# A change to a kernel

A Trainium2 kernel in Tile. Each change is traced through the code before it is run; then its result is given, and at the end why.

## The inputs

From the reference program:

~~~python
D_MODEL = 1024
BATCH = 1
SEQ = 256
DEPTH = 2
HEAD_DIM = 64
A_Q_HEADS = 8
A_KV_HEADS = 2
A_GROUP = A_Q_HEADS // A_KV_HEADS
WINDOW = 128
BLOCK = 128
ROPE_THETA = 500000.0
ROPE_DIM = HEAD_DIM // 4
A_WIDTH = A_Q_HEADS * HEAD_DIM
KV_WIDTH = A_KV_HEADS * HEAD_DIM
B_GROUPS = 8
B_GROUP_DIM = 64
B_WIDTH = B_GROUPS * B_GROUP_DIM
CHUNK = 128
EVEN_IN_WIDTH = A_WIDTH + 2 * KV_WIDTH + 2 * B_WIDTH
EVEN_MIX_WIDTH = A_WIDTH + B_WIDTH
POOL_WINDOWS = (2, 4, 8, 16)
POOL_GROUPS = len(POOL_WINDOWS)
POOL_WIDTH = D_MODEL
POOL_GROUP_DIM = POOL_WIDTH // POOL_GROUPS
MEM_LEN = 256
X_HEADS = 4
X_HEAD_DIM = D_MODEL // X_HEADS
N_EXPERTS = 16
N_EXPERT_GROUPS = 4
EXPERTS_PER_GROUP = N_EXPERTS // N_EXPERT_GROUPS
TOP_K = 2
D_EXPERT = D_MODEL // 2
ALPHA = (2.0 * DEPTH) ** 0.25
BETA = (8.0 * DEPTH) ** -0.25
LN_EPS = 1e-5
GRID_W = 64
CTX_LEN = 256
N_MIXERS = 3
Q_BLOCK = 128
ROPE_BASE = 10000.0
NORM_EPS = 1e-6
DIFF_DH = 64
DIFF_HEADS = D_MODEL // (2 * DIFF_DH)
def setup_inputs(seed=0):
    out = dict(first_inputs(seed))
    for name, value in second_inputs(seed + 1).items():
        if name != "x":
            out[name + "_2"] = value
    return out
def setup_inputs(seed=0):
    import zlib
    import numpy as np
    out = dict(_drawn_inputs(seed))
    spreads = {}
    factors = {'l0_sinks': 8.0,
     'l0_sgu_ln_b': 5.392,
     'ada_b_2': 3.25,
     'norm1_g_2': 8.0,
     'norm2_g_2': 6.848,
     'diff_q_norm_2': 8.0,
     'diff_k_norm_2': 8.0,
     'diff_lambda_q1_2': 64.0,
     'diff_lambda_k1_2': 64.0,
     'diff_lambda_q2_2': 8.0,
     'diff_lambda_k2_2': 8.0,
     'diff_subln_2': 8.0,
     'gqa_q_norm_2': 8.0,
     'gqa_k_norm_2': 8.0}
    for name, (base, spread) in spreads.items():
        noise = np.random.default_rng([zlib.crc32(name.encode()), seed]).standard_normal(out[name].shape)
        drawn = base * np.exp(spread * noise) if base else spread * noise
        out[name] = jnp.asarray(drawn.astype(out[name].dtype))
    for name, factor in factors.items():
        out[name] = (out[name] * factor).astype(out[name].dtype)
    return out
~~~

## The kernel

This version passes the check below. Parts that the changes do not touch are left out, as marked.

~~~python
import math
from contextlib import ExitStack
import numpy as np
import concourse.bass as bass
import concourse.tile as tile
from concourse import mybir
F32 = mybir.dt.float32
F32R = mybir.dt.float32r
I32 = mybir.dt.int32
AF = mybir.ActivationFunctionType
OP = mybir.AluOpType
AX = mybir.AxisListType.X
# ... lines 13 to 85 left out
def prepare(inputs):
# ... lines 87 to 107 left out
    for idx in range(5):
        l, i = divmod(idx, 3)
        for s, nm in enumerate("gb"):
            prm[:, P_LN + 16 * idx + 8 * s:P_LN + 16 * idx + 8 * s + 8] = _cols(f[f"l{l}_ln{i + 1}_{nm}"])
# ... lines 112 to 166 left out
def build(nc, tc, A, out):
    order = []
    for plan in (True, False):
        null = _Null()
        with ExitStack() as ctx:
            if plan:
                _build(null, null, null, null, ctx, order, True)
            else:
                ctx.enter_context(tc.manual_schedule())
                _build(nc, tc, A, out, ctx, order, False)
def _build(nc, tc, A, out, ctx, order, plan):
# ... lines 178 to 191 left out
    def mm(shape, nm="mm", tag="A"):
# ... lines 193 to 201 left out
        return wp.tile([128, 2048], F32, tag="raw", name="raw", bufs=3)
# ... lines 203 to 208 left out
            hi = wp.tile([128, 1024], F32R, tag="wh", name="wh", bufs=6)
# ... lines 210 to 213 left out
    class Stream:
        used, split, loaded, limit, lo, age, whole = 0, 0, 0, 2, (V, V), 0, 2
        spare = {"w": 0, "big": 0, "x": 0, "q": 0, "raw": 3}
        def room(self):
# ... lines 218 to 220 left out
            if self.loaded < len(order) and order[self.loaded][0][:-1] not in ("gate", "up", "down"):
                n["w"] = 0
            return next((k for k in n if n[k] > 0), None)
        def load(self, upto):
            while not plan and self.loaded < min(upto, len(order)):
                kind = self.room()
                if kind is None:
                    break
                name, j, _ = order[self.loaded]
                self.loaded += 1
                src = A[name][j]
                if kind in "xqw":
                    raw = [xt_("spare") if kind == "x" else q4([128, 1024], F32, "spare") if kind == "q" else
                           wp.tile([128, 1024], F32, tag=("wh", "wl")[h], name="spare", bufs=6) for h in range(2)]
                    for h in range(2):
                        nc.sync.dma_start(raw[h], src[:, 1024 * h:1024 * h + 1024])
                else:
                    raw = big([128, 2048], F32, "spare") if kind == "big" else rawt()
                    nc.sync.dma_start(raw, src)
                    raw = raw[:, :1024], raw[:, 1024:]
                self.raws.append([raw, kind, 0])
        def fill(self, upto):
            while not plan and self.split < min(upto, len(order)):
                self.load(self.split + 1)
                r, kind, _ = self.raws.pop(0)
                whole = order[self.split][2]
# ... lines 247 to 250 left out
        def get(self, name, j, raw=False):
            if plan:
                order.append((name, j, raw))
                n = _Null()
                return (n, n) if raw else [(n, n), (n, n)]
            assert order[self.used] == (name, j, raw)
            self.fill(self.used + 1)
            self.used += 1
            if raw:
                self.held.pop(0)
            return self.ready.pop(0)
        def ahead(self, n=2):
# ... lines 263 to 265 left out
            while not plan and self.split < len(order):
                ready = [o[2] for o in order[self.used:self.split]]
                raw = order[self.split][2]
# ... lines 269 to 273 left out
            self.load(len(order))
    W = Stream()
    W.ready, W.raws, W.held = [], [], []
    def mm3(ps, sh, sl, mh, ml, start, stop_):
        T.matmul(ps, sh, mh, start=start, stop=False)
        T.matmul(ps, sh, ml, start=False, stop=False)
        T.matmul(ps, sl, mh, start=False, stop=stop_)
    def rsqrt(v, n, nm, V=V):
# ... lines 282 to 284 left out
        for _ in range(3):
# ... lines 286 to 305 left out
    def tm_w(name, js, xh, xl, T_=2, tag="A", ahead=2, mid=None):
# ... lines 307 to 315 left out
        ps = mm([128, 2, 256], nm)
# ... lines 317 to 327 left out
    def ln_gb(idx, nm):
        gb = big([128, 2, 1024], F32, nm + "gb")
        G.dma_start(gb, A["lngb"][idx].to_broadcast([128, 2048]).rearrange("p (a b) -> p a b", a=2))
# ... lines 331 to 347 left out
    def ln_T(idx, tt, t, dst):
        for kq in range(2):
            p = tp([128, 4, 128], tag="tp" if t == 0 else "B")
# ... lines 351 to 362 left out
    def add_ln(idx, x_old, wname, xh, xl, nm, before, between, after, mid=None):
        gb = ln_gb(idx, nm)
        tt = big([128, 2, 1024], F32, nm + "tt")
        st = [sm(16, nm + "st") for _ in range(2)]
# ... lines 367 to 380 left out
    def ln_acc(tt, st, x_old, t, nh, ps, mid=None):
# ... lines 382 to 386 left out
    def ln_first(tt, st, x_old, wname, xh, xl, mid=None):
# ... lines 388 to 390 left out
        pss = [mm([128, 512], f"{wname}n{t}", "B") for t in range(2)]
# ... lines 392 to 394 left out
    def add_ln_router(l, x_old, wname, xh, xl, nm):
        gb = ln_gb(3 * l + 1, nm)
        tt = big([128, 2, 1024], F32, nm + "tt")
        st = [sm(16, nm + "st") for _ in range(2)]
# ... lines 399 to 408 left out
        def turned(t, kq):
            split(th[:, 4 * kq:4 * kq + 4, t * 128:t * 128 + 128], tl[:, 4 * kq:4 * kq + 4, t * 128:t * 128 + 128],
                  ps_T.pop((t, kq)))
# ... lines 412 to 443 left out
        pl = mm([128, 2, 32], "logit", "B")
# ... lines 445 to 464 left out
    def ada_half(l, j, r, tag):
        w = W.get(f"ada{l}", 2 * j + r, True)
        if r == 0:
            ada_rows.append(mm([128, 512], "ada", tag))
        ps = ada_rows[0]
        for i in range(4):
            T.matmul(ps[32 * i:32 * i + 32], csil[:, 4 * r + i], w[i // 2][:, 512 * (i % 2):512 * (i % 2) + 512],
                     start=r == 0, stop=r == 1)
        if r == 0:
            return
        ada_rows.pop()
        row = s2([128, 512], F32, "adar")
        S.copy(row, ps)
        def finish():
            p = mm([128, 4, 128], "adat", tag)
            for b in range(4):
                T.transpose(p[:, b], row[:, b * 128:b * 128 + 128], ident)
            k0 = 4 * (j % 2)
            c = P_ADAB + 48 * l + 4 * j
            d = ada[l][:, j // 2, :, k0:k0 + 4]
            V.tensor_reduce(d, p.rearrange("p b (g c) -> p c b g", g=4)[:, :2], axis=AX, op=OP.add)
            V.tensor_tensor(d, d, prm[:, None, c:c + 4].to_broadcast([128, 2, 4]), op=OP.add)
            if j % 6 == 3:
                ada_gain(l, j // 6)
            if j % 6 == 5:
                ada_ends.insert(0, lambda: ada_gate(l, j // 6, tag))
        ada_ends.append(finish)
# ... lines 492 to 507 left out
    ada_todo = [(l, j, r) for l in range(2) for j in range(12) for r in range(2)]
    ada_ends = []
    def ada_go(n=1, tag="A"):
        for _ in range(n):
            ada_step()
            if ada_todo:
                ada_half(*ada_todo.pop(0), tag)
                W.load(len(order))
    def ada_step():
        if ada_ends:
            ada_ends.pop(0)()
    def ada_end():
        while ada_ends:
            ada_ends.pop(0)()
    def load_mem(E=V, H=None):
        h, l = big([128, 8, 256], F32R, "memTh"), big([128, 8, 256], F32R, "memTl")
        raw = W.get("memT", 0, True)
# ... lines 525 to 533 left out
    else:
        W.used = W.split = W.loaded = 1
        rx, rwk = rawt(), rawt()
        wkv = [(wp.tile([128, 1024], F32R, tag="wh", name="wh", bufs=6),
                wp.tile([128, 1024], F32R, tag="wl", name="wl", bufs=6)) for _ in range(2)]
        rxv = rx.rearrange("p (k c) -> p k c", k=8)
        for q in range(4):
            c = slice(512 * q, 512 * q + 512)
            nc.sync.dma_start(rx[:, c], A["xT"][:, c])
            nc.sync.dma_start(rwk[:, c], A["w_in0"][0][:, c])
# ... lines 544 to 548 left out
    pkv = [mm([128, 256], f"pkv{t}", "B") for t in range(2)]
    tm_half(pkv, (0, 1), fmt(xh), fmt(xl), wkv, 0, 8, 256)
    W.load(2)
    nc.sync.dma_start(posi, A["pos"])
    nc.sync.dma_start(cst, A["cst"])
# ... lines 554 to 583 left out
    nc.sync.dma_start(msk, A["msk"])
    nc.sync.dma_start(prm, A["prm"])
    nc.sync.dma_start(rows, A["rows"][:, :R_LAM].to_broadcast([128, R_LAM]))
# ... lines 587 to 605 left out
    nc.sync.dma_start(wg, A["sguwT"].rearrange("p (g t) -> p g t", g=8))
    rw = s2([128, 128], F32, "rwraw")
    nc.sync.dma_start(rw, A["router"])
# ... lines 609 to 622 left out
    for t in range(2):
        W_ = (1 + t) * 128
        Sc = big([128, 8, 256], F32, "Sc")
        for hp in range(4):
            ps = mm([128, 2, 256], "sc", "B")
# ... lines 628 to 651 left out
    W.limit = 0
# ... lines 653 to 665 left out
    def router_affine():
        for l in range(2):
            ps = mm([128, 32], "raff", "B")
# ... lines 669 to 676 left out
    W.limit = 2
# ... lines 678 to 684 left out
        ps = fm_chunk(f"xk{l}", j, memh, meml, "memk")
# ... lines 686 to 713 left out
    def values0(u):
        t, kh, kc = units[u]
        if kc == 0:
            po0[t, kh] = mm([128, 4, 128], "a0", "B")
# ... lines 718 to 750 left out
    nc.sync.dma_start(sg_gb, A["sguln"].to_broadcast([128, 1024]).rearrange("p (a b) -> p a b", a=2))
# ... lines 752 to 758 left out
    for t in range(2):
        nc.sync.dma_start(x[t], A["x"][t])
# ... lines 761 to 769 left out
    pmx = [mm([128, 4, 2, 64], "pmx", "B") for _ in range(2)]
# ... lines 771 to 785 left out
                T.transpose(p[:, i], uf[:, i * 128:(i + 1) * 128], ident)
            d = (slice(None), slice(4, 8), slice(t * 128, t * 128 + 128))
            split(mh[d], ml[d], p)
    V.memset(csil, 0.0)
    S.activation(csil[:, :, :2], prm[:, P_C:P_C + 16].rearrange("p (k c) -> p k c", c=2), AF.Silu)
    def cross(l, x, xh, xl, kT, vm, mid):
        qT = big([128, 8, 256], F32, "xqT")
        for j in range(4):
            ps = fm_chunk(f"xq{l}", j, xh, xl, "xq")
            S.copy(qT[:, 2 * j:2 * j + 2], ps)
            if j % 2:
                ada_go()
        PT = big([128, 2, 4, 256], F32, "xPT")
        Ps = {}
        for t in range(2):
            ts_ = slice(t * 128, t * 128 + 128)
            mx, sums = sm(4, "xmx"), sm(4, "xsum")
            for hp in range(2):
                ps = mm([128, 2, 256], "xs", "B")
                for i in range(2):
                    for kc in range(2):
                        T.matmul(ps[:, i], qT[:, 4 * hp + 2 * i + kc, ts_], kT[:, 4 * hp + 2 * i + kc],
                                 start=kc == 0, stop=kc == 1)
                V.tensor_reduce(mx[:, 2 * hp:2 * hp + 2], ps, axis=AX, op=OP.max)
                V.tensor_scalar_mul(mx[:, 2 * hp:2 * hp + 2], mx[:, 2 * hp:2 * hp + 2], -1.0 / 16)
                P = Ps[t, hp] = s2([128, 2, 256], F32, "xP")
                for i in range(2):
                    h = 2 * hp + i
                    S.activation(P[:, i], ps[:, i], AF.Exp, bias=mx[:, h:h + 1], scale=1.0 / 16,
                                 accum_out=sums[:, h:h + 1])
                V.reciprocal(sums[:, 2 * hp:2 * hp + 2], sums[:, 2 * hp:2 * hp + 2])
                for i in range(2):
                    V.tensor_scalar_mul(P[:, i], P[:, i], sums[:, 2 * hp + i:2 * hp + i + 1])
        for _ in mid:
            pass
        for t in range(2):
            ts_ = slice(t * 128, t * 128 + 128)
            for hp in range(2):
                p = tp([128, 2, 2, 128])
                for mc in range(2):
                    for i in range(2):
                        T.transpose(p[:, mc, i], Ps[t, hp][:, i, mc * 128:mc * 128 + 128], ident)
                for mc in range(2):
                    (S.copy if mc else V.tensor_copy)(PT[:, mc, 2 * hp:2 * hp + 2, ts_], p[:, mc])
        W.ahead()
        oh, ol = big([128, 8, 256], F32R, "xoh"), big([128, 8, 256], F32R, "xol")
        for h in range(4):
            ps = mm([128, 2, 256], "xo", "B")
            for i in range(2):
                j = 2 * h + i
                for mc in range(2):
                    T.matmul(ps[:, i], vm[:, mc, j * 128:j * 128 + 128], PT[:, mc, h], start=mc == 0, stop=mc == 1)
            split(oh[:, 2 * h:2 * h + 2], ol[:, 2 * h:2 * h + 2], ps)
        return add_ln_router(l, x, f"xo{l}", fmt(oh), fmt(ol), f"ln2_{l}")
    def exp_exact(e, d, n):
        kf, r, p, sc = (sm(n, "ex" + c) for c in "krps")
        V.tensor_scalar(kf, d, 1.44269504088896341, 12582912.0, op0=OP.mult, op1=OP.add)
        V.tensor_scalar_add(kf, kf, -12582912.0)
        V.scalar_tensor_tensor(r, kf, -0.693359375, d, op0=OP.mult, op1=OP.add)
        V.scalar_tensor_tensor(r, kf, 2.12194440e-4, r, op0=OP.mult, op1=OP.add)
        V.tensor_scalar_mul(p, r, 1.9875691500e-4)
        for c in (1.3981999507e-3, 8.3334519073e-3, 4.1665795894e-2, 1.6666665459e-1, 5.0000001201e-1, 1.0):
            V.scalar_tensor_tensor(p, p, c, r, op0=OP.add, op1=OP.mult)
        V.tensor_scalar(sc.bitcast(I32), kf, 127.0, 8388608.0, op0=OP.add, op1=OP.mult)
        V.scalar_tensor_tensor(e, p, 1.0, sc, op0=OP.add, op1=OP.mult)
    def gather(l, k, ps, zh, zl, P, dst):
        ks = slice(k * 128, k * 128 + 128)
        for i, z in enumerate((zh, zl)):
            for t in range(2):
                T.matmul(ps, z[:, t, ks], P[:, t], start=i + t == 0, stop=i + t == 2)
        c = P_LN + 16 * (3 * l + 1) + k
        S.activation(dst, ps, AF.Identity, scale=prm[:, c:c + 1], bias=prm[:, c + 8:c + 9])
    def route(l, x):
        tt, zh, zl, lg, low, affine = x
        W.spare.update(w=5, x=2, big=2, q=2)
        W.whole = 16
        r3 = lambda a: a.rearrange("p (t e) -> p t e", t=2)
        g4 = lambda a: a.rearrange("p (a e) -> p a e", e=4)
        b16 = lambda a: a[:, :, None].to_broadcast([128, 2, 16])
        mx, d, e, sc, bi = sm(2, "rmx"), sm(32, "rd"), sm(32, "re"), sm(32, "rsc"), sm(32, "rbi")
# ... lines 866 to 879 stand in the diff
        tri4 = cst[:, C_TRI4:C_TRI4 + 16].rearrange("p (a b) -> p a b", a=4)[:, None].to_broadcast([128, 8, 4, 4])
        V.tensor_tensor(gt, b_o, b_s, op=OP.is_gt)
        V.tensor_tensor(eq, b_o, b_s, op=OP.is_equal)
        V.tensor_tensor(eq, eq, tri4, op=OP.mult)
        V.tensor_tensor(gt, gt, eq, op=OP.add)
        rank, sel, bs, gs = sm(32, "rank"), sm(32, "sel"), sm(32, "bs"), sm(8, "gs")
        V.tensor_reduce(g4(rank), gt, axis=AX, op=OP.add)
        V.tensor_scalar(sel, rank, 2.0, None, op0=OP.is_lt)
        V.tensor_tensor(bs, bi, sel, op=OP.mult)
        V.tensor_reduce(gs, g4(bs), axis=AX, op=OP.add)
        gm, ge, gsel = sm(2, "gm"), sm(8, "ge"), sm(8, "gsel", F32R)
        gs2, ge2, gsel2 = (a.rearrange("p (t g) -> p t g", t=2) for a in (gs, ge, gsel))
        b4 = lambda a: a[:, :, None].to_broadcast([128, 2, 4])
        V.tensor_reduce(gm, gs2, axis=AX, op=OP.max)
        for t in range(2):
            V.scalar_tensor_tensor(ge2[:, t], gs2[:, t], gm[:, t:t + 1], cst[:, C_DESC:C_DESC + 4],
                                   op0=OP.is_equal, op1=OP.mult)
        V.tensor_reduce(gm, ge2, axis=AX, op=OP.max)
        V.tensor_tensor(gsel2, ge2, b4(gm), op=OP.is_equal)
        W.limit = 0
        esel = sm(32, "esel", F32R)
        V.tensor_tensor(g4(esel), g4(sel), gsel.bitcast(F32)[:, :, None].to_broadcast([128, 8, 4]), op=OP.mult)
        pos = mm([128, 32], "pos", "B")
        tri, one = trio[:, 0], trio[:, 1]
        low()
        T.matmul(pos[:, :16], tri, esel[:, :16], start=True, stop=True)
        T.matmul(pos[:, 16:], one, esel[:, :16], start=True, stop=False)
        T.matmul(pos[:, 16:], tri, esel[:, 16:], start=False, stop=True)
        tot = mm([128, 16], "tot", "A")
        for t in range(2):
            T.matmul(tot, one, esel[:, 16 * t:16 * t + 16], start=t == 0, stop=t == 1)
        eself = esel.bitcast(F32)
        ofi, ofint = sm(1, "ofi"), cp.tile([128, 1], I32, name=f"ofint{l}")
        V.tensor_reduce(ofi, tot, axis=AX, op=OP.max)
        V.tensor_scalar(ofint, ofi, SLOTS + 0.5, None, op0=OP.is_gt)
        pm = sm(32, "posm")
        V.scalar_tensor_tensor(pm, pos, 1.0, eself, op0=OP.add, op1=OP.mult)
        Pm = [q4([128, 2, 512], F32R, "Pm") for _ in range(2)]
        def listed(h):
            for t in range(2):
                e0 = 16 * t + 8 * h
                V.tensor_tensor(Pm[h][:, t].rearrange("p (e s) -> p e s", e=8),
                                iota[:, None, :SLOTS].to_broadcast([128, 8, SLOTS]),
                                pm[:, e0:e0 + 8][:, :, None].to_broadcast([128, 8, SLOTS]), op=OP.is_equal)
        listed(0)
        comb, cd = sm(32, "comb"), sm(2, "cd")
        V.tensor_tensor(comb, sc, eself, op=OP.mult)
        V.tensor_reduce(cd, r3(comb), axis=AX, op=OP.add)
        V.reciprocal(cd, cd)
        V.tensor_tensor(r3(comb), r3(comb), b16(cd), op=OP.mult)
        listed(1)
        xg = [[big([128, 4, 512], F32, "xg") for _ in range(2)], []]
        def gather_half(h, ks, tags="AB"):
            if not xg[h]:
                xg[h] += [big([128, 4, 512], F32, "xg") for _ in range(2)]
            for k in ks:
                gather(l, k, mm([128, 512], "gat", tags[k % 2]), zh, zl, Pm[h], xg[h][k // 4][:, k % 4])
        W.limit = 2
        W.load(len(order))
        return xg, gather_half, Pm, comb, tt, affine, lambda: overflow(l, ofint, pm, comb, tt, zh, zl)
    def hidden_T(hm):
        p = tp([128, 4, 128])
        for i in range(4):
            T.transpose(p[:, i], hm[:, i * 128:(i + 1) * 128], ident)
        hT = s2([128, 4, 128], F32, "hT")
        S.copy(hT, p)
        return hT
    def gated(pg, pu, cgc):
        sg, hm = s2([128, 512], F32, "sg"), s2([128, 512], F32, "hm")
        S.activation(sg, pg, AF.Silu)
        V.scalar_tensor_tensor(hm, pu, cgc, sg, op0=OP.mult, op1=OP.mult)
        return hm
    def out_split(po):
        oh, ol = q4([128, 1024], F32R, "oh"), q4([128, 1024], F32R, "ol")
        for nh in range(2):
            c = slice(nh * 512, nh * 512 + 512)
            split(oh[:, c], ol[:, c], po[nh])
        return oh, ol
    def scatter(oh, ol, lhs, tt, t, tags=("tp", "B")):
        for nh in range(2):
# ... lines 960 to 964 left out
    def overflow(l, ofint, pm, comb, tt, zh, zl):
# ... lines 966 to 968 left out
        with tc.If(v0 > 0):
            both, P2, PT2 = s2([128, 16, 4], F32, "both"), s2([128, 2, 128], F32R, "P2"), s2([128, 2, 128], F32R, "PT2")
            x2, h2 = big([128, 2, 1024], F32, "x2"), big([128, 3, 512], F32, "h2")
            o2 = [q4([128, 1024], F32R, "o2") for _ in range(2)]
            ps = [mm([128, 512], "pg"), mm([128, 512], "pu")] + [mm([128, 512], f"po{nh}", "B") for nh in range(2)]
# ... lines 974 to 984 left out
    def beyond(l, pair, half, px, first, tt, zh, zl, P2, PT2, x2, o2, h2, ps, p, ps_, cg2):
# ... lines 986 to 997 left out
        def chunk(nm, c):
            G.dma_start(w, A[f"{nm}{l}"][bass.ds(pair, 1), c, :, 1024 * half:1024 * half + 1024]
# ... lines 1000 to 1008 left out
        V.scalar_tensor_tensor(hm, ps[1], cg2, sg, op0=OP.mult, op1=OP.mult)
# ... lines 1010 to 1025 left out
    def moe(l, x, hooks):
# ... lines 1027 to 1030 left out
        def first(p, nm, feed=None):
            ps = mm([128, 512], "p" + nm[0])
            h, b = divmod(p, 4)
            for c in range(4):
# ... lines 1035 to 1042 left out
                W.load(len(order))
            return ps
        def down(p, hT):
            po = [mm([128, 512], f"po{nh}", "B") for nh in range(2)]
            for k in range(4):
# ... lines 1048 to 1052 left out
                W.load(len(order))
# ... lines 1054 to 1056 left out
        def gains(h):
            pc = mm([128, 64], "pc", "B")
# ... lines 1059 to 1072 left out
        for p in range(9):
# ... lines 1074 to 1085 left out
            else:
                hT[p - 1] = hidden_T(hm.pop(p - 1))
# ... lines 1088 to 1109 left out
            if p:
                o[p - 1] = down(p - 1, hT.pop(p - 1))
# ... lines 1112 to 1115 left out
    W.spare.update(x=1, q=1)
    W.whole, W.lo = 4, (V, G)
    x = cross(0, x, xh, xl, kT, vm, mem_v(0, 1, vm))
    def late_mem():
# ... lines 1120 to 1123 left out
        for j in range(4):
            mem_k(1, j, kT)
            if j % 2:
                ada_go()
# ... lines 1128 to 1130 left out
    W.whole = 4
# ... lines 1132 to 1144 left out
    W.spare.update(x=1, q=1)
    W.ahead()
    band = big([128, 2, 4, 256], F32R, "band")
    G.dma_start(band.rearrange("p a b c -> p (a b c)"), A["band"].bitcast(F32R))
    invc = q4([128, 4, 256], F32, "invc")
    G.dma_start(invc, A["invc"].rearrange("p (g t) -> p g t", g=4))
    hh, hl = big([128, 2, 1024], F32R, "h1h"), big([128, 2, 1024], F32R, "h1l")
    for nh in range(2):
# ... lines 1153 to 1156 left out
        ada_go()
# ... lines 1158 to 1163 left out
        ps = mm([128, 2, 256], "pool", "AB"[g % 2])
# ... lines 1165 to 1178 left out
    ada_go()
# ... lines 1180 to 1182 left out
        ps = mm([128, 2, 256], "mapd")
# ... lines 1184 to 1195 left out
    ada_go()
# ... lines 1197 to 1200 left out
    W.spare.update(x=1, q=1)
# ... lines 1202 to 1204 left out
    def hT_tiles(nm):
        return [[big([128, 4, 512], F32R, nm + str(i)) for i in range(2)] for _ in range(2)]
# ... lines 1207 to 1225 left out
    def rms_T(*args):
        for _ in rms_steps(*args):
# ... lines 1228 to 1264 left out
    def rope_tables(name, dh, off, E=V):
        n = dh // 4
        raw = s2([128, 2, 2, dh], F32, "rtraw")
        G.dma_start(raw.rearrange("p a b c -> p (a b c)"), A[name])
        gains = s2([128, 2, dh], F32, "gains")
        G.dma_start(gains.rearrange("p a b -> p (a b)"), A["rows"][:, off:off + 2 * dh].to_broadcast([128, 2 * dh]))
# ... lines 1271 to 1295 left out
    def residual(ps, t, nh, gate, ss=None, E=V):
# ... lines 1297 to 1305 left out
    def lambda_():
        lt, ls = s2([128, 2, 64], F32, "lt"), sm(2, "ls")
        lr = s2([128, 4, 64], F32, "lr4")
        G.dma_start(lr, A["rows"][:, R_LAM:R_LAM + 256].to_broadcast([128, 256]).rearrange("p (a b) -> p a b", b=64))
# ... lines 1310 to 1315 left out
    class Quarter:
# ... lines 1317 to 1320 left out
                lo = [wp.tile([128, 1024], F32R, tag=t, name=t, bufs=6) for t in ("wh", "wl")]
# ... lines 1322 to 1328 left out
        def half(self, part, xc, t, last):
# ... lines 1330 to 1342 left out
            if t == 1:
                self.scale(1)
                self.end(part, xc, self.ps.pop((part, xc)))
# ... lines 1346 to 1367 left out
        def turn(self, age=0):
            self.scale(2 * age)
            while self.todo and self.todo[0][0] >= age * (1 + self.todo[0][1]):
                _, part, xc, qs, _ = self.todo.pop(0)
# ... lines 1372 to 1384 left out
    class Unit:
# ... lines 1386 to 1389 left out
        def scores(self):
# ... lines 1391 to 1394 left out
            pss = [mm([128, 512], "dsc", "B")[:, :n] for _ in range(2)]
# ... lines 1396 to 1403 left out
        def exps(self):
            n, (pss, mx, rq) = 128 * self.nk, self.pend
            self.P = []
            for m in range(2):
                P = s2([128, 512], F32, "dP")
# ... lines 1409 to 1425 left out
        def values(self):
# ... lines 1427 to 1431 left out
                T.matmul(po[:, self.ti], self.P[1][:, kc * 128:(kc + 1) * 128],
                         self.Q.v[:, self.k0 + kc, self.h * 128:self.h * 128 + 128],
                         start=kc == 0, stop=kc == self.nk - 1)
            if self.ti == 1:
                g = self.finish(self.po.pop(key), self.rs.pop(key))
                next(g)
                self.os.append(g)
        def finish(self, po, rs):
            b4 = lambda a: a[:, :, None].to_broadcast([128, 4, 128])
            os_, sq, ss = q4([128, 4, 128], F32, "os"), s2([128, 4, 128], F32, "osq"), sm(4, "oss")
            V.tensor_tensor(os_, po, b4(rs), op=OP.mult)
            S.activation(sq, os_, AF.Square)
            yield
            V.tensor_reduce(ss, sq, axis=AX, op=OP.add)
            G.tensor_scalar(ss, ss, 1.0 / 128, RMS_EPS, op0=OP.mult, op1=OP.add)
            r = rsqrt(ss, 4, "or", G)
            yield
            V.tensor_tensor(os_, os_, b4(r), op=OP.mult)
            yield
            p = tp([128, 4, 128])
            for t in range(4):
                T.transpose(p[:, t], os_[:, t], ident)
            if self.Q.qd not in oTs:
                oTs[self.Q.qd] = big([128, 2, 2, 512], F32R, "oT")
            pf, oT = p.rearrange("p t c -> p (t c)"), oTs[self.Q.qd]
            S.activation(oT[:, self.h, 0], pf, AF.Copy, scale=sub8)
            V.scalar_tensor_tensor(oT[:, self.h, 1], pf, sub8, oT[:, self.h, 0].bitcast(F32),
                                   op0=OP.mult, op1=OP.subtract)
    def out_step():
        for g in list(Unit.os):
            if next(g, 0) == 0:
                Unit.os.remove(g)
    def swiglu(l, xcs, hT, fills, end, hooks={}):
        nt = 2 * len(xcs)
        n = 128 * nt
        tiles = order4[-nt:]
        hid, pend = {}, []
        raws = iter(range(11))
        def next_half():
            if not pend:
                pend.extend(W.get(f"dn{l}", next(raws)))
            return pend.pop(0)
        def products(ps, hi, lo, cs):
            for k in range(8):
                c = slice(k * 128, k * 128 + 128)
                h_, l_ = (h[k // 4][:, k % 4, cs] for h in hT)
                T.matmul(ps[:, cs], hi[:, c], h_, start=k == 0, stop=False)
                T.matmul(ps[:, cs], hi[:, c], l_, start=False, stop=False)
                T.matmul(ps[:, cs], lo[:, c], h_, start=False, stop=k == 7)
        def chunk(j, first=None):
            w = W.get(f"gu{l}", j)
            pss = [mm([128, 512], "fg"), mm([128, 512], "fu")]
            if first is None:
                for ps, (hi, lo) in zip(pss, w):
                    products(ps, hi, lo, slice(0, n))
            else:
                for ps, (hi, lo) in zip(pss, w):
                    products(ps, hi, lo, slice(256, 512))
                first()
                for ps, (hi, lo) in zip(pss, w):
                    products(ps, hi, lo, slice(0, 256))
            W.ahead()
            sg = s2([128, 512], F32, "fsg")
            S.activation(sg[:, :n], pss[0][:, :n], AF.Silu)
            V.tensor_tensor(sg[:, :n], pss[1][:, :n], sg[:, :n], op=OP.mult)
            hd = hid[j] = q4([128, 2, 512], F32R, "hid")
            split(hd[:, 0, :n], hd[:, 1, :n], sg[:, :n])
        def down_half(ps, t, j, half, i0, i1):
            hi, lo = half
            ts_ = slice(t * 128, t * 128 + 128)
            for i in range(2):
                c = slice(i * 512, i * 512 + 512)
                mm3(ps, hid[j + i][:, 0, ts_], hid[j + i][:, 1, ts_], hi[:, c], lo[:, c],
                    i == 0 and i0, i == 1 and i1)
        chunk(0, fills)
        ada_step()
        chunk(1)
        ada_end()
        gate = {xc: gate_row(l, 1, xc) for xc in xcs}
        k0 = 0
# ... lines 1512 to 1519 stand in the diff
                    for i in range(nk // 2):
                        h = next_half()
                        for t in tiles:
                            down_half(pss[t], t, k0 + 2 * i, h, i == 0, i == nk // 2 - 1)
                        W.ahead(2)
                    for t in tiles:
                        residual(pss[t], t, nh, gate)
            k0 += nk
        hs = [[next_half() for _ in range(nk // 2)] for _ in range(2)]
        k0 -= nk
        last = [(0, 0), (1, 0), (0, 1), (1, 1)]
        if len(xcs) > 1:
            last = [(2, 0), (2, 1), (3, 0), (3, 1)] + last
        for n, (t, nh) in enumerate(last):
            if n in hooks:
                hooks[n]()
            W.ahead(1)
            ps = mm([128, 512], "fd", "AB"[n % 2])
            for i, h in enumerate(hs[nh]):
                down_half(ps, t, k0 + 2 * i, h, i == 0, i == nk // 2 - 1)
            end(ps, t, nh, gate)
    hT = Lh = Ll = None
    Qs, oTs = [], {}
    def context_rows():
        W.spare["x"] = 1
        lambda_()
        for t in range(2):
            xs4[2 + t] = xt_(f"c{t}")
            G.dma_start(xs4[2 + t], A["ctx"][t])
    def context_start():
        nonlocal hT, Lh, Ll, tabs
        ss = ss_tile("ssc")
        rope = rope_tables("ax64", 64, R_QN, G)
        square_sum(ss, 2)
        next(rope)
        yield
        square_sum(ss, 3)
        z = rms_z(ss, 1, "c0", G)
        yield
        tabs = next(rope)
        yield
        hT = hT_tiles("h0")
        Lh, Ll = lhs_of(hT)
        rms_T(0, 0, 1, hT, z)
        Qs.append(Quarter(0))
        W.lo = V, V
        gb5.append(ln_gb(5, "ln3_1"))
        yield
    tabs, gb5 = None, []
    cs = context_start()
    last, tt = moe(1, x, {1: context_rows, **{p: lambda: next(cs) for p in (4, 5, 6, 8)}})
    W.whole = 4
    mv, zx = sm(4, "ln3_1mv"), []
    for t in range(2):
        last(t, (("tp", "tp"), ("A", "A"))[t])
        st = sm(16, "ln3_1st")
        for hf in range(2):
            ln_stats(tt, t, hf, st)
        V.bn_aggr(mv[:, 2 * t:2 * t + 2], st[:, :12])
        if t == 0:
            W.lo, W.limit = (G, G), 2
            W.ahead(2)
    v = sm(2, "ln3_1v")
    V.tensor_scalar_add(v, mv[:, 1::2], LN_EPS)
    r = rsqrt(v, 2, "ln3_1r")
    for t in range(2):
        V.scalar_tensor_tensor(tt[:, t], tt[:, t], mv[:, 2 * t:2 * t + 1], gb5[0][:, 0], op0=OP.subtract, op1=OP.mult)
    W.lo, W.limit = (V, V), 3
    W.ahead(3)
    PARTS = 1, 0, 2
    def context_group(part):
        for t in range(2):
            Qs[0].half(PARTS[part], 1, t, False)
        W.limit = 2 - part
        W.ahead()
    context_group(0)
    ss = sm(2, "ss0")
    for t in range(2):
        xs4[t] = xt_(f"y{t}")
        V.scalar_tensor_tensor(xs4[t], tt[:, t], r[:, t:t + 1], gb5[0][:, 1], op0=OP.mult, op1=OP.add)
# ... lines 1600 to 1607 left out
    ada_go(2)
    Qs[0].turn()
    ada_go(2)
# ... lines 1611 to 1613 left out
    def step(u, fills):
        fills = list(fills)
        def fill():
            if fills:
                fills.pop(0)()
# ... lines 1619 to 1644 left out
    step(3, [lambda: ada_go(2)])
# ... lines 1646 to 1664 left out
        ps = mm([128, 512], "dout")
# ... lines 1666 to 1670 left out
    W.limit = 2
    for u in range(4, 27):
# ... lines 1673 to 1677 left out
        if u in (10, 14):
            ada_go(2)
    gate = [gate_row(0, 0, c) for c in range(2)]
    todo = [lambda t=t, nh=nh: out_part(t, nh) for nh in range(2) for t in order4]
    for u in range(27, 33):
        step(u, [todo.pop(0)])
    ss = ss_tile("ss1")
    ada_end()
    while Unit.os:
        out_step()
        if todo:
            todo.pop(0)()
# ... lines 1690 to 1705 left out
    ada_go(1, "B")
    next(cT)
    ada_go(1, "B")
# ... lines 1709 to 1715 left out
    W.age, W.lo = 0, (V, V)
    W.load(len(order))
    zx = rms_z(ss, 0, "fx")
    ss = ss_tile("ss2")
    rope, zc, cT = rope_tables("ax128", 128, R_GQ), None, None
    def before_last():
        ada_step()
        W.lo = V, G
        next(rope)
    def context_norm():
        ada_end()
        nonlocal zc
        zc = rms_z(ss, 1, "gc")
    def context_T():
        nonlocal cT, hT
        hT2 = hT_tiles("h1")
        cT = rms_steps(1, 0, 1, hT2, zc)
        next(cT)
        next(cT)
        hT = hT2
        W.ahead()
    swiglu(0, (0, 1), hT, lambda: rms_T(0, 1, 0, hT, zx),
           lambda ps, t, nh, g: residual(ps, t, nh, g, *((ss,) if t > 1 else (None, G))),
           {0: before_last, 4: context_norm, 6: context_T})
    for _ in cT:
        pass
    for t in range(2):
        square_sum(ss, t)
    zx = rms_z(ss, 0, "gx")
    Lh, Ll = lhs_of(hT)
    kT = [q4([128, 2, 512], F32R, "gkT") for _ in range(2)]
    vv = q4([128, 4, 256], F32, "gv")
    qT = [big([128, 8, 256], F32R, "gqT") for _ in range(2)]
    hs = W.get("gkv", 0) + W.get("gkv", 1)
    W.limit = 1
    W.ahead()
    def norm_scale(ss_, n, nm):
        G.tensor_scalar(ss_, ss_, 1.0 / 128, RMS_EPS, op0=OP.mult, op1=OP.add)
        return rsqrt(ss_, n, nm, G)
    def heads_in(dst, ps, ss_, nh):
        sq = s2([128, 128], F32, "gsq")
        S.copy(dst.rearrange("p h d -> p (h d)"), ps)
        for h in range(nh):
            S.activation(sq, ps[:, h * 128:h * 128 + 128], AF.Square, accum_out=ss_[:, h:h + 1])
    ks, kss, kr = {}, {}, {}
    def kv_tile(t, mid=None):
        xc = t // 2
        ps = mm([128, 512], "gkv", "B")
        tm_half({t: ps}, (t,), Lh, Ll, hs[:2], 0, 8)
        if mid:
            mid()
        tm_half({t: ps}, (t,), Lh, Ll, hs[2:], 4, 8)
        if t % 2 == 0:
            ks[xc], kss[xc] = s2([128, 2, 2, 128], F32, "gks"), sm(4, "gkss")
        heads_in(ks[xc][:, t % 2], ps[:, :256], kss[xc][:, 2 * (t % 2):2 * (t % 2) + 2], 2)
        S.copy(vv[:, t], ps[:, 256:])
        if t % 2:
            kr[xc] = norm_scale(kss[xc], 4, "gkr")
            if xc == 0:
                rotate(ks[xc], 2, 2, 0, 128, tabs[1])
    def k_turn(xc):
        k = ks[xc].rearrange("p t h d -> p (t h) d")
        V.tensor_tensor(k, k, kr[xc][:, :, None].to_broadcast([128, 4, 128]), op=OP.mult)
        p = tp([128, 2, 2, 128])
        for h in range(2):
            for t in range(2):
                T.transpose(p[:, h, t], ks[xc][:, t, h], ident)
        p = p.rearrange("p h t c -> p h (t c)")
        hi, lo = (d[:, :, 256 * xc:256 * xc + 256] for d in kT)
        if xc:
            g = prm[:, P_GKG:P_GKG + 1]
            S.activation(hi, p, AF.Copy, scale=g)
            V.scalar_tensor_tensor(lo, p, g, hi.bitcast(F32), op0=OP.mult, op1=OP.subtract)
        else:
            split(hi, lo, p)
    kv_tile(2)
    xT = rms_steps(1, 0, 0, hT, zx)
    kv_tile(3, lambda: (next(xT), next(xT)))
    for _ in xT:
        pass
    tabs = next(rope)
# ... lines 1797 to 1803 stand in the diff
    def q_half(g, i, t):
        if t == 0:
            hs[:] = W.get("gq", 2 * g + i)
            W.ahead()
        if i == 0:
            pq[t, g] = mm([128, 512], "gq", "BA"[g])
        tm_half({t: pq[t, g]}, (t,), Lh, Ll, hs, 4 * i, 8)
    def q_heads(g, t):
        if t == 0:
            qss[g] = sm(8, "gqss")
        q = qs[t, g] = s2([128, 1, 4, 128], F32, "gqs")
        heads_in(q[:, 0], pq.pop((t, g)), qss[g][:, 4 * t:4 * t + 4], 4)
        rotate(q, 1, 4, t, 128, tabs[0], (V, G)[g])
        if t:
            r = norm_scale(qss[g], 8, "gqr")
            rq[g] = sm(8, "grq")
            G.tensor_scalar_mul(rq[g], r, 128 ** -0.5)
    def q_turn(g, t):
        p, q = tp([128, 4, 128]), qs.pop((t, g))
        for h in range(4):
            T.transpose(p[:, h], q[:, 0, h], ident)
        split(*(d[:, 4 * g:4 * g + 4, t * 128:(t + 1) * 128] for d in qT), p)
    for i in range(2):
        for t in range(2):
# ... lines 1828 to 1833 stand in the diff
            k_turn(0)
        q_turn(0, t)
    os_ = []
    Pg, PTs = {}, {}
    def g_scores(u):
        kv, t, hq = u // 8, u // 4 % 2, u % 4
        ps = mm([128, 512], "gsc", "B")
        mm3(ps, *(d[:, 4 * kv + hq, t * 128:(t + 1) * 128] for d in qT), *(d[:, kv] for d in kT), True, True)
        m, s = sm(1, "gmx"), sm(1, "gsum")
        r = rq[kv][:, 4 * t + hq:4 * t + hq + 1]
        V.tensor_reduce(m, ps, axis=AX, op=OP.max)
        V.scalar_tensor_tensor(m, m, -1.0, r, op0=OP.mult, op1=OP.mult)
        P = s2([128, 512], F32, "gP")
        S.activation(P, ps, AF.Exp, bias=m, scale=r, accum_out=s)
        Pg[u] = P, s
    def g_norm(u):
        P, s = Pg[u]
        V.reciprocal(s, s)
        V.tensor_scalar_mul(P, P, s)
    def g_turn(u):
        kv, t, hq = u // 8, u // 4 % 2, u % 4
        if hq == 0:
            PTs[u // 4] = big([128, 4, 4, 128], F32, "gPT")
        P, _ = Pg.pop(u)
        p = tp([128, 4, 128])
        for kc in range(4):
            T.transpose(p[:, kc], P[:, kc * 128:(kc + 1) * 128], ident)
        (S.copy if hq % 2 else V.tensor_copy)(PTs[u // 4][:, :, hq], p)
    def g_values(b):
        kv, t = divmod(b, 2)
        po = mm([128, 4, 128], "gpo")
        for kc in range(4):
            T.matmul(po, vv[:, kc, kv * 128:(kv + 1) * 128], PTs[b][:, kc], start=kc == 0, stop=kc == 3)
        if not os_:
            os_.extend(big([128, 8, 256], F32R, "go") for _ in range(2))
        split(*(d[:, 4 * kv:4 * kv + 4, t * 128:t * 128 + 128] for d in os_), po)
    for i in range(21):
        if i < 16:
            g_scores(i)
        if 1 <= i < 17:
            g_norm(i - 1)
        if 1 <= i < 3:
            q_heads(1, i - 1)
        if i < 2:
            q_half(1, 1, i)
        if i in (6, 8):
            q_turn(1, i // 2 - 3)
        if i == 1:
            hs = W.get("gout", 0), W.get("gout", 1)
            W.limit = 1
            W.ahead()
        if i in (3, 7, 11, 15):
            ada_go(2)
        if 3 <= i < 19:
            g_turn(i - 3)
        if i >= 8 and i % 4 == 0:
            g_values(i // 4 - 2)
    ada_end()
    W.spare["big"], W.whole = 2, 4
    ss = ss_tile("ss3")
    pss = [mm([128, 512], "gout") for _ in range(2)]
    for i in range(2):
        tm_half(pss, (0, 1), *map(fmt, os_), hs[i], 4 * i, 8)
        W.ahead()
        W.limit = 2
    for t in range(2):
        residual(pss[t], t, 0, gate, ss)
    hs = W.get("gout", 2) + W.get("gout", 3)
    W.ahead(1)
    hT = hT_tiles("f1")
    rT = [rms_tile(1, 1, hT, ss, t) for t in range(2)]
    for t in range(2):
        ps = mm([128, 512], "gout", "B")
        tm_half({t: ps}, (t,), *map(fmt, os_), hs, 0, 8)
        residual(ps, t, 1, gate, ss)
        next(rT[t])
    for t in range(2):
        ada_go(2)
        next(rT[t])
    W.lo = V, V
# ... lines 1914 to 1919 left out
def kernel(**inputs):
# ... lines 1921 to 1924 left out
    A = {n: nc.dram_tensor(n, a.shape, mybir.dt.from_np(a.dtype), kind="ExternalInput").ap()
         for n, a in arrays.items()}
    out = nc.dram_tensor("out_0_dram", (2, 128, 1024), F32, kind="ExternalOutput").ap()
    with tile.TileContext(nc) as tc:
        build(nc, tc, A, out)
    r = _run(nc, [arrays], core_ids=[0])
    return r.results[0]["out_0_dram"].reshape(1, 256, 1024)
~~~

## The check

Each version is built for the chip and then run in the instruction-level simulator with its race detector on. The run must end, and the outputs must be finite and agree with the reference within bounds. A version can fail by a data race, a semaphore race, a deadlock, NaN or inf, wrong values, a read of memory that it has not written, or a refusal by the build. The simulator fills memory that was never written with NaN and refuses most reads of bytes that still belong to an earlier tile. Tile gives a tile its slot at its first write; tiles of one tag take their slots in the order in which the code first writes them, while other ready work may be reordered; a deadlock over slots is found when the kernel is built.

## Change 1, to the kernel above

~~~diff
--- before.py
+++ after.py
@@ -866,14 +866,18 @@
         V.tensor_reduce(mx, r3(lg), axis=AX, op=OP.max)
         for t in range(2):
             V.tensor_scalar(r3(d)[:, t], r3(lg)[:, t], mx[:, t:t + 1], -87.0, op0=OP.subtract, op1=OP.max)
-        ada_go(2)
+        for _ in range(4):
+            ada_half(*ada_todo.pop(0), "A")
+            W.load(len(order))
         exp_exact(e, d, 32)
         den = sm(2, "rden")
         V.tensor_reduce(den, r3(e), axis=AX, op=OP.add)
         V.reciprocal(den, den)
         V.tensor_tensor(r3(sc), r3(e), b16(den), op=OP.mult)
         V.tensor_tensor(r3(bi), r3(sc), rows[:, None, R_BIAS:R_BIAS + 16].to_broadcast([128, 2, 16]), op=OP.add)
-        ada_go(2)
+        for _ in range(4):
+            ada_half(*ada_todo.pop(0), "A")
+            W.load(len(order))
         gt, eq = s2([128, 8, 4, 4], F32, "rgt"), s2([128, 8, 4, 4], F32, "req")
         b_o = g4(bi)[:, :, None, :].to_broadcast([128, 8, 4, 4])
         b_s = g4(bi)[:, :, :, None].to_broadcast([128, 8, 4, 4])
@@ -1512,8 +1516,8 @@
         for b, nk in enumerate(FFN_BLOCKS):
             for j in range(k0 + 1 + (b == 0), k0 + nk + (b < 3)):
                 chunk(j)
-                if l == 0 and j in (5, 11, 17):
-                    ada_go(2, "B")
+                if l == 0 and j in (5, 11):
+                    ada_go(1, "B")
             if b < 3:
                 for nh in range(2):
                     pss = {t: mm([128, 512], "fd", "B" if i < 3 else "A") for i, t in enumerate(tiles)}
@@ -1797,7 +1801,6 @@
     gate = [gate_row(1, 0, 0)]
     kv_tile(0)
     kv_tile(1)
-    k_turn(1)
     W.limit = 2
     W.ahead()
     qs, qss, rq, pq = {}, {}, {}, {}
@@ -1828,6 +1831,8 @@
             q_half(0, i, t)
             if i:
                 q_heads(0, t)
+        if i == 0:
+            k_turn(1)
     for t in range(2):
         q_half(1, 0, t)
         if t == 0:
~~~

### Trace

1. Hunks in order.
   - Route, first site: `ada_go(2)` becomes four bare `ada_half(*ada_todo.pop(0), "A")` plus `W.load`. It touches PSUM tag A, the `s2` tiles `adar`, and the lists `ada_todo` and `ada_ends`.
   - Route, second site: the same replacement.
   - `swiglu`: `j in (5, 11, 17)` with `ada_go(2, "B")` becomes `j in (5, 11)` with `ada_go(1, "B")`. It touches PSUM tag B and `ada_rows`.
   - `k_turn(1)` moves from after `kv_tile(1)` to after the first `i` pass of `q_half(0, i, t)`. It touches tag tp, `ks[1]`, `kr[1]` and `kT`.

2. Does the number of halves still work out? `ada_todo` has 2·12·2 = 48 entries. The passing code's calls are:
   - `cross` 2 per layer, 4;
   - `late_mem` 2;
   - the two routes 8;
   - the pool part 2+1+1 = 4, if the deeply indented `ada_go()` runs twice;
   - the two `ada_go(2)` around `Qs[0].turn()` 4;
   - `step(3)` 2;
   - u = 10 and 14, 4;
   - `ada_go(1, "B")` twice, 2;
   - `swiglu(0)` 6;
   - the loop over i in (3, 7, 11, 15) 8;
   - the end 4.

   The sum is 48, which confirms the reading. The change adds 8 in the routes and removes 4 in `swiglu`, so there are 52 opportunities. The surplus falls on the last `ada_go` calls, which test `if ada_todo:`. The bare pops run at counts far below 48, so none pops an empty list. The `W.get` order is recorded by the plan pass with the same code, so `assert order[self.used] == ...` holds.

3. Do bare halves break a pair? Each group of four starts at an even count: 2 after `cross(0)`, and an even count before route 1. The r values therefore run 0, 1, 0, 1. `ada_rows.append(mm(...))` at r = 0 is followed at once by the r = 1 matmuls, `S.copy(row, ps)` and `ada_rows.pop()`. PSUM is released within the pair, so tag A is not the trouble here.

4. The bare calls skip `ada_step()`, so finishes queue up. After `cross(0)` none is pending, and after route 0 four are, each holding an `adar` tile from `s2`. Does this exhaust the `s2` slots when `rgt`, `req`, `sg`, `hm` and `hT` follow? The `s2` definition and its slot count are in left-out lines, as are the moe hooks, so this stays open and carries no weight.

5. Are modulation values ready when read? Finishes run in FIFO order, and the gate closure is inserted at the front after j%6 == 5. Later `ada_go` calls drain one entry each. Inside `swiglu`, `ada_end()` runs before `gate = {xc: gate_row(l, 1, xc) ...}`. Halves are consumed earlier than before, and layer 0's 24 are consumed by the end of route 1 (count in step 6). No value arrives late by the printed lines.

6. Which parity does the `swiglu` call meet? New count:
   - `cross(0)` 2, route 0 to 10, `late_mem` to 12;
   - pool part to 16, `cross(1)` to 18, route 1 to 26;
   - two `ada_go(2)` to 30, `step(3)` to 32, u = 10 and 14 to 36;
   - two `ada_go(1, "B")` to 38.

   38 is even, so the call at j = 5 takes an r = 0 half and the call at j = 11 takes its r = 1 half. If the unseen `late_mem` placement differs, the parity does not, since it contributes two.

7. What lives between j = 5 and j = 11? At j = 5, `ada_rows.append(mm([128, 512], "ada", tag))` takes a B bank, and four matmuls with `start=True, stop=False` write it. At r = 0 the function returns, so `S.copy(row, ps)`, the only reader, is not reached until j = 11. The B bank stays owned across everything in between.

8. Does a down block fall in between? `raws = iter(range(11))` gives 11 weight entries of two halves; each half serves two chunks for one of the two `nh`, so there are 22 chunks. `b < 3` shows four blocks. `FFN_BLOCKS` is in left-out lines. Even sizes follow from `nk // 2`, and 6, 6, 6, 4 would fit the old sites 5, 11, 17. In that case block 0 runs chunks 2 to 6, then the down part, and block 1 runs chunks 7 to 12. The calls sit in different blocks, so block 0's down part runs with the row open. It would take one block spanning both sites to avoid this, which fits badly with four blocks over 22 chunks.

9. How many B banks does that down part need? `pss = {t: mm([128, 512], "fd", "B" if i < 3 else "A") ...}` over four tiles takes three B and one A at once. All four are live through the `for i in range(nk // 2)` loop, since `residual(pss[t], ...)` comes after it. With the open row, four B banks are needed simultaneously.

10. How many B banks exist? The Trainium skill gives 8 banks per partition, and these full `[128, 512]` fp32 tiles fill one each (2 KiB). The tags printed are tp, A and B; the counts are in left-out lines. Splitting four `fd` tiles as three B and one A, beside a chunk that needs `fg` and `fu` in A, is the arrangement for B = 3 and A = 3, leaving tp = 2. If B had four banks, all four `fd` tiles could go there without taking a bank from the chunks. So B = 3 is the likely reading, inferred rather than printed.

11. Follow it with B = 3. The row holds one B bank and the first two `fd` B tiles take the other two. The third `fd` B tile's first write, a matmul in `down_half`, waits for a B release. The first two `fd` tiles are released only by `residual`, which comes after all tiles' accumulation. The row is released only by `S.copy` after the r = 1 matmuls at j = 11. Those matmuls come later on TensorE, and under `tc.manual_schedule()` each engine issues its instructions in the order in which the kernel wrote them. Nothing can release a bank, so the wait is circular. In the passing code `ada_go(2, "B")` opened and closed a row at one site, so no row crossed a down part.

12. Could B = 4 save it? With a free pool, three `fd` tiles plus the row fit exactly, and nh = 1 reuses the three after `residual`. With strict rotation, nh = 1's first B tile lands on the held slot and stalls too.

13. The `k_turn(1)` move. `ks[1]` and `kr[1]` are written by `kv_tile(2)` and `kv_tile(3)`, before either position. Between the old and new positions stand two `q_half(0, 0, t)`, which write only `pq` banks in B and weight tiles. `k_turn(1)` uses tp and writes columns 256 to 511 of `kT`, whose first reader is `g_scores(0)`, later. `q_heads`, which takes `s2` tiles, runs only at i = 1, after the moved call. This closes.

14. Weighing. The deciding fault is the open ada row across the three-B down part in `swiglu(0)`. It holds on every schedule if B has three banks, and is found when slots are assigned at build. The extra `adar` tiles in route could run into the same kind of failure earlier. No path to wrong values or unwritten reads appeared. The forecast is a slot deadlock, with the remaining doubt on the unprinted B count.

Verdict before the run: it deadlocks (chance of passing: 12 in 100).

### Result

The version deadlocked.

~~~text
DeadlockException: Deadlock detected!
Tile fd_11835 (needed by I-11849, InstMatmult from kernel.py::278) is waiting for a slot of tag 'B' of pool 'ps' (bufs=3); all of that tag's slots are held by ada_11760, fd_11833, fd_11834.
Tile wh_11919 (needed by I-11921, InstTensorCopy from kernel.py::204) is waiting for a slot of tag 'wh' (without tag= or offset=, a tile's tag is its name) of pool 'wts' (bufs=6); all of that tag's slots are held by wh_11744, wh_11748, wh_11817, wh_11821, wh_11861, wh_11865.
Tile raw_11927 (needed by I-11928, InstDMACopy from kernel.py::239) is waiting for a slot of tag 'raw' (without tag= or offset=, a tile's tag is its name) of pool 'wts' (bufs=3); all of that tag's slots are held by raw_11765, raw_11825, raw_11869.
If the tiles on a line above must be live at the same time, raise bufs= for their tag or give some of them another tag.
  line 1933, in kernel: with tile.TileContext(nc) as tc:
~~~

## Trying a fix

Step 11 already found this fault. The first line shows fd_11835 waiting for tag 'B' (bufs=3), held by ada_11760, the row opened at j = 5, and fd_11833 and fd_11834. Running both halves at one site avoids this; the wh and raw waits likely follow from the stalled TensorE.

~~~diff
--- before.py
+++ after.py
@@ -1517,6 +1517,6 @@
             for j in range(k0 + 1 + (b == 0), k0 + nk + (b < 3)):
                 chunk(j)
-                if l == 0 and j in (5, 11):
-                    ada_go(1, "B")
+                if l == 0 and j == 5:
+                    ada_go(2, "B")
             if b < 3:
                 for nh in range(2):
~~~

The r = 1 half now follows its r = 0 half at j = 5, so S.copy frees the B bank before the down part. The swiglu still takes two halves, so every later count keeps its parity. The new risk is that one adar tile stays pending until before_last, longer than in the passing version, though never more than one. The moved weight order and the untested later part with k_turn(1) leave some doubt. Chance of passing: 77 in 100.

The patched version passed the check.

The run confirms the forecast, though not on a chip, where the patched version was not run. The patch cures the fault: the row opens and closes at j = 5. It adds no ordering edge and keeps two halves in `swiglu`, the fuller `route` and the moved `k_turn(1)`; it gives up only the spread over two sites. No run tested the `k_turn(1)` hunk alone.

## Why change 1 failed

The rule is that the bank taken at r = 0 stays owned until its only reader, `S.copy(row, ps)`, has run at r = 1, so tiles of its tag that are live together in between count beside it against `bufs`. It comes from the slot allocation, which frees a slot only after the tile's last use. Before the change `ada_go(2, "B")` opened and closed the row at one site.

On a chip. The build stops while the instructions are being ordered, so no program exists and nothing reaches a chip.

The trace in hindsight. The forecast was right. Steps 6, 7, 9 and 11 decided it. Recounted: 48 halves; 52 opportunities after the change, 10 taken after route 0, 26 after route 1, 38 before `swiglu(0)`. Step 10 inferred three B banks and step 8 guessed the block sizes, both from left-out lines; the message confirms the first, and the row held beside two `fd` tiles with a third waiting confirms that a down part falls between the sites. Step 12's four-bank case is thereby moot. Step 4's doubt about queued `adar` tiles is settled, since the patched version passes with the bare halves in `route`. It passes with `k_turn(1)` at its new place too, which agrees with step 13. Step 5 is wrong in one detail that decides nothing: `ada_go(n)` calls `ada_step()` n times, so `ada_go(2)` drains up to two entries, not one.

To carry over. When a call that issued a start half and a closing half together is split over two sites, find the most tiles of the same PSUM tag that are live at once between the sites and compare that count plus the open one with the tag's `bufs`.
